# A change to a kernel

A Trainium2 kernel in Tile. Each change is traced through the code before it is run; then its result is given, and at the end why.

## The inputs

From the reference program:

~~~python
D_MODEL = 1024
BATCH = 1
SEQ = 256
DEPTH = 1
HEAD_DIM = 64
N_HEADS_MOBA = 8
N_HEADS_SB = 8
MOBA_WIDTH = N_HEADS_MOBA * HEAD_DIM
SB_WIDTH = N_HEADS_SB * HEAD_DIM
N_BRANCHES = 2
IN_WIDTH = 3 * MOBA_WIDTH + 3 * SB_WIDTH + N_BRANCHES * D_MODEL
MOBA_BLOCK = 256
MOBA_TOPK = 3
MOBA_Q_CHUNK = 16
SB_Q_BLOCK = 128
D_FF = 2816
CONV_WIDTH = 3
REL_BUCKETS = 32
REL_MAX_DIST = 128
NORM_EPS = 1e-6
NEG_INF = -1e30
DEPTH_2 = 2
GRID_W = 64
CTX_LEN = 256
EPS = 1e-6
A_WIDTH = D_MODEL // 2
A_CONV_W = 31
B_GROUPS = 4
B_WIDTH = D_MODEL // 2
B_GROUP_DIM = B_WIDTH // B_GROUPS
C_WIDTH = D_MODEL // 2
C_CONV_W = 3
N_Q_HEADS = (D_MODEL // 2) // HEAD_DIM
N_KV_HEADS = max(N_Q_HEADS // 4, 1)
Q_GROUP = N_Q_HEADS // N_KV_HEADS
ATT_WIDTH = N_Q_HEADS * HEAD_DIM
KV_WIDTH = N_KV_HEADS * HEAD_DIM
WINDOW = 128
BLOCK = 128
ROPE_BASE = 10000.0
NEG_INF_2 = -1e30
EVEN_IN = 3 * A_WIDTH + 2 * B_WIDTH
EVEN_MIX = A_WIDTH + B_WIDTH
ODD_MIX = C_WIDTH + ATT_WIDTH
def setup_inputs(seed=0):
    out = dict(first_inputs(seed))
    for name, value in second_inputs(seed + 1).items():
        if name != "x":
            out[name + "_2"] = value
    return out
def setup_inputs(seed=0):
    import zlib
    import numpy as np
    out = dict(_drawn_inputs(seed))
    spreads = {}
    factors = {'b_conv': 4.628,
     'ctx_2': 16.248,
     'c_ctx_2': 7.575,
     'e_norm_2': 8.0,
     'e_b_mod_2': 5.238,
     'e_a_conv_b_2': 8.0,
     'e_a_ln_g_2': 8.0,
     'e_a_ln_b_2': 8.0,
     'e_a_pw_b_2': 8.0,
     'o_norm_2': 7.673,
     'o_b_mod_2': 3.637,
     'o_sink_2': 8.0,
     'final_norm_2': 8.43}
    for name, (base, spread) in spreads.items():
        noise = np.random.default_rng([zlib.crc32(name.encode()), seed]).standard_normal(out[name].shape)
        drawn = base * np.exp(spread * noise) if base else spread * noise
        out[name] = __import__('jax').numpy.asarray(drawn.astype(out[name].dtype))
    for name, factor in factors.items():
        out[name] = (out[name] * factor).astype(out[name].dtype)
    return out
~~~

## The kernel

This version passes the check below. Parts that the changes do not touch are left out, as marked.

~~~python
import math
from contextlib import ExitStack, nullcontext
import numpy as np
import concourse.bass as bass
import concourse.tile as tile
from concourse import mybir
from concourse._compat import with_exitstack
F = mybir.dt.float32
R = mybir.dt.float32r
AF = mybir.ActivationFunctionType
ALU = mybir.AluOpType
PSUM = bass.MemoryType.PSUM
DRAM = bass.MemoryType.DRAM
T = 256
D = 1024
DFF = 2816
KW = {"schedule_with_timeline_sim": True}
NEG = -1e30
EPS = 1e-6
BIG = 13
def _bucket(n):
    n_f = np.maximum(n, 16).astype(np.float32)
    large = 16 + (np.log(n_f / np.float32(16)) / np.float32(math.log(8.0)) * np.float32(16)).astype(np.int32)
    return np.where(n < 16, n, np.minimum(large, 31))
def shape_constants():
    f = np.float32
    p = np.arange(128)
    eye = np.eye(128, dtype=f)
    tri = (p[:, None] >= p[None, :]).astype(f)
    ones = np.ones((128, 128), f)
    swap = np.zeros((128, 128), f)
    swap[p, p ^ 16] = 1.0
    stick = np.where(p[:, None] < p[None, :], 0.0, NEG).astype(f)
# ... lines 34 to 38 left out
    sel[:, 4] = 1.0 / (32 * D)
    sel[:, 5] = 1.0 / (32 * 512)
    k_0 = np.concatenate([eye, sel, ones], axis=1).astype(f)
    k_a = np.concatenate([tri, swap, stick, z, stick], axis=1).astype(f)
    i = np.arange(384)
    n = 255 - i
    hot = np.zeros((32, 384), f)
    hot[_bucket(np.maximum(n, 0)), i] = (n >= 0).astype(f)
    pad = np.where(n >= 0, 0.0, NEG).astype(f)
    k_b = np.concatenate([hot, np.repeat(pad[None], 32, 0)], axis=1).astype(f)
    t = np.arange(T)
    ang = 2.0 * np.pi * ((t[:, None] * t[None, :]) % T) / T
    cs = np.concatenate([np.cos(ang), np.sin(ang)], axis=1) / 16.0
    k_c = cs.reshape(2, 128, 512).transpose(1, 0, 2).reshape(128, 1024).astype(f)
    ang = 2.0 * np.pi * ((p[:, None] * p[None, :]) % 128) / 128
    k_d = (np.concatenate([np.cos(ang), -np.sin(ang)], axis=1) / math.sqrt(128.0)).astype(f)
    inv = np.power(f(10000.0), -np.arange(16, dtype=f) / f(16))
    pos = np.stack([t // 64, t % 64]).astype(f)
    d = p % 64
    a = pos[d // 32] * inv[d % 16][:, None]
    sgn = np.where((d % 32) < 16, -1.0, 1.0).astype(f)[:, None]
    k_e = np.concatenate([np.cos(a), np.sin(a) * sgn], axis=1).astype(f)
    m1 = np.where(p[None, :] >= p[:, None], 0.0, NEG).astype(f)
    m0 = np.where(p[None, :] <= p[:, None], 0.0, NEG).astype(f)
    k_f = np.concatenate([m1, z, z, z, m0, z, z], axis=1).astype(f)
    return {"k_0": k_0, "k_a": k_a, "k_b": k_b, "k_c": k_c, "k_d": k_d, "k_e": k_e, "k_f": k_f}
class Parts:
    def __init__(self, hi, lo, per):
        self.hi, self.lo, self.per = hi, lo, per
    def h(self, k):
        return self.hi[k // self.per][:, k % self.per]
    def l(self, k):
        return self.lo[k // self.per][:, k % self.per]
    def hs(self, k, n):
        return self.hi[k // self.per][:, k % self.per : k % self.per + n]
    def ls(self, k, n):
        return self.lo[k // self.per][:, k % self.per : k % self.per + n]
@with_exitstack
def whole(ctx: ExitStack, tc: tile.TileContext, I, out):
    nc = tc.nc
    V, S, PE, G, Q = nc.vector, nc.scalar, nc.tensor, nc.gpsimd, nc.sync
    cp = ctx.enter_context(tc.tile_pool(name="cp", bufs=1))
    wp = ctx.enter_context(tc.tile_pool(name="wp", bufs=4))
    bp = ctx.enter_context(tc.tile_pool(name="bp", bufs=BIG))
    xp = ctx.enter_context(tc.tile_pool(name="xp", bufs=4))
    tp = ctx.enter_context(tc.tile_pool(name="tp", bufs=6))
    up = ctx.enter_context(tc.tile_pool(name="up", bufs=2))
    sp = ctx.enter_context(tc.tile_pool(name="sp", bufs=8))
    mm = ctx.enter_context(tc.tile_pool(name="mm", bufs=3, space=PSUM))
    at = ctx.enter_context(tc.tile_pool(name="at", bufs=4, space=PSUM))
    sm = ctx.enter_context(tc.tile_pool(name="sm", bufs=1, space=PSUM))
    dp = ctx.enter_context(tc.tile_pool(name="dp", bufs=1, space=DRAM))
    uid = [0]
    def nm(s):
        uid[0] += 1
        return f"{s}_{uid[0]}"
    def big(shape, dt=F, s="b"):
        return bp.tile(shape, dt, tag="b4", name=nm(s))
    def tmp(shape, dt=F, s="t"):
        return tp.tile(shape, dt, tag="t2", name=nm(s))
    def tmp3(shape, s="t3", dt=F):
        return tp.tile(shape, dt, tag="t3", name=nm(s), bufs=4)
    def tmpw(shape, s):
        return tp.tile(shape, F, tag="ws", name=nm(s), bufs=3)
    def small(n, s="s"):
        return sp.tile([128, n], F, tag=f"s{n}", name=nm(s))
    wide = [False, 0]
    def bank(s="ps"):
        if wide[0]:
            wide[1] += 1
            if wide[1] % 2:
                return abank(s)
        return mm.tile([128, 512], F, tag="mm", name=nm(s))
    def abank(s="pa"):
        return at.tile([128, 512], F, tag="at", name=nm(s))
    def two(ap):
        return ap.rearrange("p (a b) -> p a b", a=2)
    def blocks(ap):
        return ap.rearrange("p a (b c) -> p (a b) c", c=128)
    def reverse(ap):
        return blocks(ap)[:, :, ::-1]
    pos = {}
    vT = {}
    def r128(ap):
        return ap.rearrange("(n p) -> n p", p=128)
    def vrows(tl, specs, key, q=None):
        r = 0
        for name, ap in specs:
            n = ap.shape[0]
            (q or G).dma_start(tl[r : r + n, :], ap)
            pos[name] = (key, r)
            r += n
        return r
    def vtrans(key, tl, n):
        ps = abank()
        PE.transpose(ps[:, :n], tl[:n, :], eye[:n, :n])
        o = cp.tile([128, n], F, tag=f"vT{key}", name=f"vT{key}")
        V.tensor_copy(o, ps[:, :n])
        vT[key] = o
    def col(name, i, n=1):
        k, r = pos[name]
        return vT[k][:, r + i : r + i + n]
    k0 = cp.tile([128, 262], F, tag="k0", name="k0")
    eye, sel, ones = k0[:, 0:128], k0[:, 128:134], k0[:, 134:262]
    c_rows = tmp([8, 128], s="cr")
    Q.dma_start(c_rows, r128(I["c"][0]))
    Q.dma_start(k0, I["k_0"])
    def tokens(src, s):
        t = [big([128, D], s=s) for _ in range(2)]
        for a in range(2):
            Q.dma_start(t[a], src[0, 128 * a : 128 * a + 128, :])
        return t
    x_in = tokens(I["x"], "xin")
    last, newest = [None], [None]
    def load(src, nk, ncol):
        raw = wp.tile([128, 2048], F, tag="raw", name=nm("raw"))
        v = raw[:, : nk * ncol].rearrange("p (k c) -> p k c", k=nk)
        Q.dma_start(v, src.rearrange("(k p) c -> p k c", p=128))
        return v
    def split(v, k, c, after=None):
        h = wp.tile([128, k, c], R, tag="wh", name=nm("wh"))
        l = wp.tile([128, k, c], R, tag="wl", name=nm("wl"))
        S.copy(h, v)
        with tc.issue_after(after) if after else nullcontext():
            last[0] = V.tensor_tensor(l, v, h.bitcast(F), op=ALU.subtract).ins
        return h, l
    def split_to(src, hv, lv):
        S.copy(hv, src)
        V.tensor_tensor(lv, src, hv.bitcast(F), op=ALU.subtract)
    def parts(k, s, new=big):
        nt = -(-k // 4)
        return Parts([new([128, 4, 256], R, s + "h") for _ in range(nt)],
                     [new([128, 4, 256], R, s + "l") for _ in range(nt)], 4)
    def stream(s):
        return parts(8, s, lambda shape, dt, s: xp.tile(shape, dt, tag="x", name=nm(s)))
    cz1 = cp.tile([128, 8, 32], F, tag="cz1", name="cz1")
    cz2 = cp.tile([128, 8, 32], F, tag="cz2", name="cz2")
    G.memset(cz1, 0.0)
    G.memset(cz2, 0.0)
    nhalf = cp.tile([128, 4], F, tag="nhalf", name="nhalf")
    G.memset(nhalf, -0.5)
    def silu_cols(cols_ap, n, dsts):
        th = small(n, "th")
        S.activation(th, cols_ap, AF.Tanh, scale=0.5)
        V.scalar_tensor_tensor(th, th, 1.0, cols_ap, op0=ALU.add, op1=ALU.mult)
        for i, d in enumerate(dsts):
            V.tensor_scalar(d, th[:, 8 * i : 8 * i + 8], 0.5, None, op0=ALU.mult)
    ps = abank()
# ... lines 187 to 189 left out
    pending = []
    def flush():
        while pending:
            pending.pop(0)()
    def mod_done(dst, cps, kind, bname, g, i0, n):
        bc = col(bname, i0, n)
        if kind == "sc":
            V.scalar_tensor_tensor(dst, cps, 1.0, bc, op0=ALU.add, op1=ALU.add)
            V.tensor_tensor(dst, dst, col(g, i0 % 8, n), op=ALU.mult)
        else:
            V.tensor_tensor(dst, cps, bc, op=ALU.add)
            if kind == "half":
                V.tensor_scalar(dst, dst, 0.5, None, op0=ALU.mult)
    wa, we, wo = I["w_ada"][0], I["e_w_mod_2"][0], I["o_w_mod_2"][0]
    todo = []
    for w, cz, off, b, kind, g, outs in (
# ... lines 206 to 215 left out
        ts = [cp.tile([128, 8], F, tag=nm("mc"), name=nm("mc")) for _ in outs]
# ... lines 217 to 220 left out
    def mod_products(cz, raws, early=False):
        ps = sm.tile([128, 512], F, tag="sm", name=nm("psm"))
        for k in range(4):
            for q in range(4):
                kk = 4 * (q % 2) + k
                PE.matmul(ps[32 * q : 32 * q + 32, 0:128], cz[:, kk, :], raws[q // 2][:, kk, :],
                          start=k == 0, stop=k == 3, tile_position=(0, 32 * q))
        ms = tmp([128, 128], s="msb")
        (V.tensor_copy if early else S.copy)(ms, ps[:, 0:128])
        return ms
    def mod_load():
        spec = todo.pop(0)
        o0 = spec[2] + 256 * spec[3]
        loaded.append((spec, load(spec[0][:, o0 : o0 + 256], 8, 256)))
    def mod_mul():
        (w, cz, off, i, b, kind, g, outs, ts), raw = loaded.pop(0)
        ms = mod_products(cz, [raw[:, :, 0:128], raw[:, :, 128:256]])
        def finish():
            pc = abank("pmc")
            PE.matmul(pc[:, 0:4], ms, sel[:, 0:4], start=True, stop=True)
            cps = pc[:, 0:4].rearrange("p (q s) -> p q s", s=2)
            for j, o in enumerate(outs):
                mod_done(ts[j][:, 2 * i : 2 * i + 2], cps[:, :, j], kind, b, g, off // 128 + 2 * i, 2)
                if i == 3:
                    cols[o] = ts[j]
        pending.append(finish)
    def fill(n, limit=99):
        for _ in range(n):
            flush()
            if loaded:
                mod_mul()
            if todo and n_todo - len(todo) < limit:
                mod_load()
    def need(name):
        flush()
        while name not in cols:
            fill(1)
            flush()
    def transposed(xin, xT):
        for k2 in range(4):
            ps = abank()
            for j in range(2):
                for a in range(2):
                    k = 2 * k2 + j
                    PE.transpose(ps[:, 256 * j + 128 * a : 256 * j + 128 * a + 128],
                                 xin[a][:, 128 * k : 128 * k + 128], eye)
            if k2 % 2:
                S.copy(xT[:, 2 * k2 : 2 * k2 + 2, :], two(ps))
            else:
                V.tensor_copy(xT[:, 2 * k2 : 2 * k2 + 2, :], two(ps))
    def rstd_tokens(xin):
        ss = small(2, "ss")
        for a in range(2):
            junk = big([128, D], s="junk")
            S.activation(junk, xin[a], AF.Square, accum_out=ss[:, a : a + 1])
        V.tensor_scalar(ss, ss, 1.0 / D, EPS, op0=ALU.mult, op1=ALU.add)
        r = small(2, "rstd")
        G.tensor_tensor(r, ss, nhalf[:, 0:2], op=ALU.pow)
        return r
    class Sums:
        def __init__(self, n, m=1):
            self.ps = abank()
            self.n, self.m = n, m
            self.i = [0] * m
            self.late = []
        def later(self, sl, w=0):
            self.late.append((sl, w))
        def catch_up(self):
            for sl, w in self.late:
                self.add(sl, w)
            self.late = []
        def add(self, sl, w=0):
            i = self.i[w]
            g = i % 4
            PE.matmul(self.ps[32 * g : 32 * g + 32, 256 * w : 256 * w + 256], ones[:, 0:32], sl,
                      start=w == 0 and i < 4, stop=i >= self.n - 4, tile_position=(0, 32 * g),
                      skip_group_check=True)
            self.i[w] += 1
        def result(self, s):
            self.catch_up()
            w = 256 * self.m
            part = tmp([128, 512], s="part")
            S.copy(part[:, :w], self.ps[:, :w])
            ps = abank()
            for t in range(2 * self.m):
                PE.matmul(ps[:, t : t + 1], part[:, 128 * t : 128 * t + 128], sel[:, s : s + 1],
                          start=t == 0, stop=True, skip_group_check=True)
            return ps[:, 0 : 2 * self.m]
    def plain_squares(c, xT, sums):
        sq = tmp([128, 256], s="sq")
        S.activation(sq, xT[:, c], AF.Square)
        sums.later(sq)
    def rstd_of(mean_sq, n=2):
        ve = small(n, "ve")
        V.tensor_scalar(ve, mean_sq, EPS, None, op0=ALU.add)
        r = small(n, "rstd")
        G.tensor_tensor(r, ve, nhalf[:, 0:n], op=ALU.pow)
        return r
    def spread(r):
        ps = abank()
        dg = tmp([128, 2, 128], s="dg")
        V.tensor_tensor(dg, eye[:, None, :].to_broadcast([128, 2, 128]), r[:, :, None].to_broadcast([128, 2, 128]),
                        op=ALU.mult)
        PE.matmul(ps[:, 0:256], ones, dg.rearrange("p a b -> p (a b)"), start=True, stop=True)
        return ps[:, 0:256]
    def modulated(xT, rb, A, B, X, ks=range(8)):
        for k in ks:
            u = tmp([128, 256], s="um")
            V.scalar_tensor_tensor(u, xT[:, k], A[:, k : k + 1], rb, op0=ALU.mult, op1=ALU.mult)
            S.activation(X.h(k), u, AF.Identity, bias=B[:, k : k + 1])
            newest[0] = V.scalar_tensor_tensor(X.l(k), u, B[:, k : k + 1], X.h(k).bitcast(F), op0=ALU.add,
                                               op1=ALU.subtract).ins
    def mac_b(dst, h, l, c, X, k, kk, first, last):
        wh, wl = h[:, kk, c : c + 128], l[:, kk, c : c + 128]
        PE.matmul(dst, wh, X.h(k), start=first, stop=False, skip_group_check=True)
        PE.matmul(dst, wh, X.l(k), start=False, stop=False, skip_group_check=True)
        PE.matmul(dst, wl, X.h(k), start=False, stop=last, skip_group_check=True)
    def proj_b(src, nk, Xs, evac, hook=None):
        ncol = src.shape[1]
        wid = min(512 if nk == 4 else 256, ncol)
        kc = min(nk, 8)
        ns = len(Xs)
        for c in range(0, ncol, wid):
            raws = [(k0_, min(kc, nk - k0_)) for k0_ in range(0, nk, kc)]
            pss = None
            for k0_, kn in raws:
                rv = load(src[128 * k0_ : 128 * (k0_ + kn), c : c + wid], kn, wid)
                per = min(1024 // kc, wid)
                if pss is None:
                    pss = [bank() for _ in range(wid // 128 * ns // 2)]
                for s0 in range(0, wid, per):
                    h, l = split(rv[:, :, s0 : s0 + per], kn, per)
                    for j in range(per // 128):
                        ct = s0 // 128 + j
                        for kk in range(kn):
                            k = k0_ + kk
                            for i, X in enumerate(Xs):
                                u = ct * ns + i
                                dst = pss[u // 2][:, 256 * (u % 2) : 256 * (u % 2) + 256]
                                mac_b(dst, h, l, 128 * j, X, k, kk, k == 0 and u % 2 == 0, k == nk - 1)
                        if k0_ + kn == nk and (ns == 2 or ct % 2 == 1):
                            evac(c // 128 + ct, pss[(ct * ns + ns - 1) // 2])
                if hook:
                    hook()
    def proj_a(src, Xs, evac, hook=None):
        pss = [bank() for _ in range(2)] + [abank() for _ in range(2 * len(Xs) - 2)]
        for c in range(2):
            raw = load(src[512 * c : 512 * c + 512, :], 4, 512)
            for s in range(2):
                h, l = split(raw[:, 2 * s : 2 * s + 2, :], 2, 512)
                for kk in range(2):
                    mac_a(pss, Xs, h[:, kk], l[:, kk], 4 * c + 2 * s + kk)
            if hook:
                hook()
        for i, p in enumerate(pss):
            evac(i, p)
    def mac_a(pss, Xs, wh, wl, k):
        for i, p in enumerate(pss):
            X, t0 = Xs[i // 2], 128 * (i % 2)
            xh, xl = X.h(k)[:, t0 : t0 + 128], X.l(k)[:, t0 : t0 + 128]
            PE.matmul(p, xh, wh, start=k == 0, stop=False)
            PE.matmul(p, xl, wh, start=False, stop=False)
            PE.matmul(p, xh, wl, start=False, stop=k == 7)
    xT = cp.tile([128, 8, 256], F, tag="xT", name="xT")
    X = stream("xm")
    A_m = cp.tile([128, 8], F, tag="A_m", name="A_m")
    B_m = cp.tile([128, 8], F, tag="B_m", name="B_m")
    win = I["w_in"][0]
    v0, v1 = tmp([128, 128], s="v0"), tmp([128, 128], s="v1")
    def ada_load(k):
        res = []
        for i in range(2):
            t = tmp3([128, 8, 128], "ada")
            c0 = 1024 * i + 128 * k
            Q.dma_start(t, wa[:, c0 : c0 + 128].rearrange("(k p) c -> p k c", p=128))
            res.append(t)
        return res
    def ada_use(k, ms):
        ps = abank()
        PE.matmul(ps[:, 0:4], ms, sel[:, 0:4], start=True, stop=True)
        mod_done(B_m[:, k : k + 1], ps[:, 0:1], "sh", "b_ada", None, k, 1)
        mod_done(A_m[:, k : k + 1], ps[:, 2:3], "sc", "b_ada", "g_mix", 8 + k, 1)
        modulated(xT, rb, A_m, B_m, X, [k])
    def win_load(k):
        r0, r1 = 128 * k, 128 * (k + 1)
        return load(win[r0:r1, 0:1024], 1, 1024), load(win[r0:r1, 1024:1536], 1, 512)
    def win_qk(k):
        h, l = hl[k][0]
        for ct in range(8):
            mac_b(acc_q[ct // 2][:, 256 * (ct % 2) : 256 * (ct % 2) + 256], h, l, 128 * ct, X, k, 0,
                  k == 0 and ct % 2 == 0, k == 7)
            if k == 7 and ct % 2 == 1:
                o, i = (qa if ct < 4 else ka_)[:, ct % 4 - 1 : ct % 4 + 1, :], two(acc_q[ct // 2])
                if ct < 4:
                    V.tensor_scalar(reverse(o), blocks(i), 0.125, None, op0=ALU.mult)
                else:
                    V.tensor_copy(o, i)
    def win_v(k):
        h, l = hl[k][1]
        mac_a(acc_v, [X], h[:, 0], l[:, 0], k)
    nb = vrows(v0, [("b_ada", r128(I["b_ada"][0])), ("g_mix", r128(I["g_mix"][0]))], 0, Q)
    n1 = vrows(v1, [
        ("c2", r128(I["c_2"][0])), ("cx", r128(I["c_ctx_2"])),
        ("g_ffn", r128(I["g_ffn"][0])), ("e_norm", r128(I["e_norm_2"][0])), ("o_norm", r128(I["o_norm_2"][0])),
        ("e_b", r128(I["e_b_mod_2"][0])), ("g_final", r128(I["g_final"])),
    ], 5)
    ada, wins, ms, hl = {}, {}, {}, {}
    def split_win(k, after=None):
        v, w = wins[k]
        hl[k] = split(v, 1, 1024, after), split(w, 1, 512, after)
    ada[0] = ada_load(0)
    wins[0] = win_load(0)
# ... lines 433 to 437 left out
    ms[0] = mod_products(cz1, ada[0], True)
    V.tensor_copy(rb, rbp)
    ada_use(0, ms[0])
    split_win(0, newest[0])
    acc_q = [bank() for _ in range(3)] + [abank()]
    acc_v = [abank() for _ in range(2)]
    for i in range(8):
        if i == 7:
            va = big([128, 2, 512], s="va")
            qa = big([128, 4, 256], s="qa")
            ka_ = big([128, 4, 256], s="ka")
        if i + 1 < 8:
            ada[i + 1] = ada_load(i + 1)
            wins[i + 1] = win_load(i + 1)
            ms[i + 1] = mod_products(cz1, ada[i + 1])
        win_qk(i)
        if i + 1 < 8:
            ada_use(i + 1, ms[i + 1])
            split_win(i + 1)
        win_v(i)
        if i == 3:
            ka = cp.tile([128, 640], F, tag="ka", name="ka")
            Q.dma_start(ka, I["k_a"])
            tri, swap, stick = ka[:, 0:128], ka[:, 128:256], ka[:, 256:640]
            kb = big([32, 768], s="kb")
            Q.dma_start(kb, I["k_b"])
            rl = sp.tile([8, 32], F, tag="rl", name="rl", bufs=1)
            Q.dma_start(rl, I["rel_bias"])
            ps = abank()
            PE.transpose(ps[:32, :8], rl, eye[:8, :8])
            rlT = sp.tile([32, 8], F, tag="rlT", name="rlT", bufs=1)
            V.tensor_copy(rlT, ps[:32, :8])
            ps = abank()
            PE.matmul(ps[:8, :384], rlT, kb[:, 0:384], start=True, stop=True)
            bz = tmp([8, 384], s="bz")
            V.tensor_tensor(bz, ps[:8, :384], kb[:8, 384:768], op=ALU.add)
            dr = dp.tile([8, 384], F, tag="dr", name="dr")
            Q.dma_start(dr, bz)
        if i == 5:
            hk = [big([128, 4, 256], s="hk") for _ in range(2)]
            for j in range(2):
                Q.dma_start(hk[j], bass.AP(tensor=dr.tensor, offset=dr.offset + 4 * 384 * j,
                                           ap=[[1, 128], [384, 4], [1, 256]]))
        if i == 1:
            vtrans(5, v1, n1)
            silu_cols(vT[5][:, 0:16], 16, [cz2[:, :, 0], cz2[:, :, 1]])
    for i in range(2):
        S.copy(va[:, i], acc_v[i])
    cT = cp.tile([128, 8, 256], F, tag="cT", name="cT")
    c_in = tokens(I["ctx_2"], "cin")
    rbc = cp.tile([128, 256], F, tag="rbc", name="rbc")
    def qk_proj(c0, scale, s, n):
        o = big([128, 4, 256], s=s)
        def ev(ct, ps):
            V.tensor_scalar(o[:, ct - 1 : ct + 1, :], two(ps), scale, None, op0=ALU.mult)
        proj_b(win[:, c0 : c0 + 512], 8, [X], ev, hook=lambda: (run(moba, 1), fill(n, 8)))
        return o
    def pv_pair(hp, v, pT, X_o, rev=False):
        ps = abank()
        for j in range(2):
            hc = 128 * hp + 64 * j
            PE.matmul(ps[64 * j : 64 * j + 64, 0:256], v[:, 0, hc : hc + 64], pT[:, j, 0:256],
                      start=True, stop=False, tile_position=(0, 64 * j), skip_group_check=True)
        for j in range(2):
            hc = 128 * hp + 64 * j
            PE.matmul(ps[64 * j : 64 * j + 64, 128:256], v[:, 1, hc : hc + 64], pT[:, j, 256:384],
                      start=False, stop=True, tile_position=(0, 64 * j), skip_group_check=True)
        src, h, l = ps[:, None, 0:256], X_o.hs(hp, 1), X_o.ls(hp, 1)
        split_to(*((reverse(src), blocks(h), blocks(l)) if rev else (src, h, l)))
    XA = parts(4, "oa")
    def moba_1(hp):
        qp = [abank(), abank()]
        for j in range(2):
# ... lines 511 to 533 left out
    def moba_2(hp, s):
        pT = tmp3([128, 2, 384], "pT")
        for j in range(2):
            ps = abank()
            b0 = 384 * j
            for d in (0, 128, 256):
                PE.transpose(ps[:, d : d + 128], s[:, b0 + d : b0 + d + 128], eye)
            S.copy(pT[:, j], ps[:, 0:384])
        pv_pair(hp, va, pT, XA, True)
    def steps(n, *stages):
        vals = [None] * n
        for i in range(n + len(stages) - 1):
            for d, f in enumerate(stages):
                if 0 <= i - d < n:
                    vals[i - d] = f(i - d, vals[i - d]) if d else f(i - d)
            yield
    def run(gen, n=999):
        for _ in range(n):
            if next(gen, 1) == 1:
                return
    def paced(gen, n):
        with tc.issue_after(last[0]):
            run(gen, n)
    moba = steps(4, moba_1, moba_2)
    run(moba, 1)
    qb = qk_proj(1536, 0.125, "qb", 1)
    transposed(c_in, cT)
    sums = Sums(8)
    for k in range(8):
        plain_squares(k, cT, sums)
    S.copy(rbc, spread(rstd_of(sums.result(4))))
    kb_ = qk_proj(2048, 1.0, "kb", 2)
    run(moba)
    vb = big([128, 2, 512], s="vb")
    proj_a(win[:, 2560:3072], [X], lambda i, ps: S.copy(vb[:, i], ps), hook=lambda: fill(2, 8))
    XB = parts(4, "ob")
    def stick_1(hp):
        zs = tmp3([128, 2, 384], "zs")
        for j in range(2):
            ps = abank()
            qh = qb[64 * j : 64 * j + 64, hp, :]
            kh = kb_[64 * j : 64 * j + 64, hp, :]
            PE.matmul(ps[:, 0:256], kh[:, 0:128], qh, start=True, stop=True, skip_group_check=True)
            PE.matmul(ps[:, 256:384], kh[:, 128:256], qh[:, 128:256], start=False, stop=True, skip_group_check=True)
            V.tensor_tensor(zs[:, j], ps[:, 0:384], stick, op=ALU.add)
        l = tmp3([128, 2, 384], "lg")
        S.activation(l, zs, AF.Abs)
        S.activation(l, l, AF.Exp, scale=-1.0)
        S.activation(l, l, AF.Ln, bias=1.0)
        V.scalar_tensor_tensor(l, zs, 0.0, l, op0=ALU.max, op1=ALU.add)
        return zs, l
    def stick_2(hp, zl):
        zs, l = zl
        for j in range(2):
            ps = abank()
            PE.matmul(ps[:, 0:256], tri, l[:, j, 0:256], start=True, stop=False, skip_group_check=True)
            PE.matmul(ps[:, 128:256], ones, l[:, j, 256:384], start=False, stop=True, skip_group_check=True)
            PE.matmul(ps[:, 256:384], tri, l[:, j, 256:384], start=False, stop=True, skip_group_check=True)
            V.tensor_tensor(zs[:, j], zs[:, j], ps[:, 0:384], op=ALU.subtract)
        S.activation(zs, zs, AF.Exp)
        return zs
    def stick_3(hp, zs):
        pv_pair(hp, vb, zs, XB)
    def put(key, specs):
        tl = tmp([128, 128], s="vr")
        vtrans(key, tl, vrows(tl, specs, key))
# ... lines 600 to 607 left out
    V.tensor_scalar(vT[4], vT[4], 0.5, None, op0=ALU.mult)
    need("sc_ec")
    XC = parts(8, "xc")
    modulated(cT, rbc, cols["sc_ec"], cols["sh_ec"], XC)
    ewin = I["e_w_in_2"][0]
    valc = big([128, 4, 256], s="valc")
    def ev_valc(ct, ps):
        V.tensor_copy(valc[:, ct - 1 : ct + 1, :], two(ps))
    tc.keep_in_program_order(S.preload_act_table_set("natural_log_exp_and_others"))
    sticks = steps(4, stick_1, stick_2, stick_3)
    run(sticks, 1)
    proj_b(ewin[:, 0:512], 8, [XC], ev_valc, hook=lambda: (run(sticks, 2), fill(2, 12)))
    run(sticks)
    def conv_glu(X, U, val, i, hook=None):
        c0 = 2 * i
        G.memset(U[:, c0 : c0 + 2, 0:15], 0.0)
        G.memset(U[:, c0 : c0 + 2, 271:286], 0.0)
        def ev(ct, ps):
            ct += c0
            t = tmp([128, 2, 256], s="ag")
            S.activation(t, two(ps), AF.Tanh, scale=0.5)
            V.scalar_tensor_tensor(U[:, ct - 1 : ct + 1, 15:271], t, 1.0, val[:, ct - 1 : ct + 1, :],
                                   op0=ALU.add, op1=ALU.mult)
        proj_b(ewin[:, 512 + 256 * i : 768 + 256 * i], 8, [X], ev, hook=hook)
    def conv_taps(U, cv, cs=range(4)):
        for c in cs:
            acc = cv[:, c]
            V.tensor_scalar(acc, U[:, c, 0:256], col("a_w", c), col("a_b", c), op0=ALU.mult, op1=ALU.add)
            yield
            for t in range(1, 31):
                V.scalar_tensor_tensor(acc, U[:, c, t : t + 256], col("a_w", 4 * t + c), acc,
                                       op0=ALU.mult, op1=ALU.add)
                yield
    def layer_norm(cv, LU):
        ps = abank()
# ... lines 643 to 646 left out
        sums = Sums(4)
# ... lines 648 to 661 left out
    XM = parts(8, "mix")
    Uc = up.tile([128, 4, 286], F, tag="u", name="Uc")
# ... lines 664 to 667 left out
        c0 = 256 * cg
        def tanh_to(t):
            return lambda ct, ps: S.activation(t, two(ps), AF.Tanh, scale=0.5)
        def ev_a(ct, ps):
            V.scalar_tensor_tensor(m, ta, 1.0, two(ps), op0=ALU.add, op1=ALU.mult)
        def ev_b(ct, ps):
            V.scalar_tensor_tensor(tb, tb, 1.0, two(ps), op0=ALU.add, op1=ALU.mult)
            V.tensor_tensor(tb, tb, m, op=ALU.add)
            split_to(tb, XM.hs(2 * cg, 2), XM.ls(2 * cg, 2))
# ... lines 677 to 685 left out
    need("gt_m")
    def residual(xT, gate, sums, squares):
        def ev(ct, ps):
            sums.catch_up()
            for j in range(2):
                c = ct - 1 + j
                V.scalar_tensor_tensor(xT[:, c], ps[:, 256 * j : 256 * j + 256], gate[:, c : c + 1], xT[:, c],
                                       op0=ALU.mult, op1=ALU.add)
                squares(c, xT, sums)
        return ev
    sums = Sums(8)
    proj_b(I["w_out"][0], 8, [XM], residual(xT, cols["gt_m"], sums, plain_squares), hook=lambda: fill(1, 20))
    need("sc_f")
    X = stream("xf")
# ... lines 700 to 703 left out
    XH = parts(22, "hf")
    wup = I["w_up"][0]
    def conv3(c0, ps, dst):
        for j in range(2):
            c = c0 + j
            p = ps[:, 256 * j : 256 * j + 256]
            S.activation(dst[:, j], p, AF.Identity, scale=col("w_c2", c), bias=col("b_conv", c))
            V.scalar_tensor_tensor(dst[:, j, 1:], p[:, :-1], col("w_c1", c), dst[:, j, 1:],
                                   op0=ALU.mult, op1=ALU.add)
            V.scalar_tensor_tensor(dst[:, j, 2:], p[:, :-2], col("w_c0", c), dst[:, j, 2:],
                                   op0=ALU.mult, op1=ALU.add)
    def up_pair(i):
        val = tmp([128, 2, 256], s="val")
        def ev_gt(ct, ps):
            gt = tmp([128, 2, 256], s="gate")
            conv3(22 + 2 * i, ps, gt)
            S.activation(gt, gt, AF.Gelu_apprx_tanh)
            V.tensor_tensor(gt, gt, val, op=ALU.mult)
            split_to(gt, XH.hs(2 * i, 2), XH.ls(2 * i, 2))
        proj_b(wup[:, 256 * i : 256 * i + 256], 8, [X], lambda ct, ps: conv3(2 * i, ps, val))
        proj_b(wup[:, DFF + 256 * i : DFF + 256 * i + 256], 8, [X], ev_gt, hook=lambda: (paced(ctaps, 1), fill(1, 26)))
# ... lines 725 to 727 left out
    sums = Sums(8, 2)
    def both_squares(c, xT, sums):
        sq = tmp([128, 2, 256], s="sq")
        S.activation(sq[:, 0], xT[:, c], AF.Square)
        S.activation(sq[:, 1], xT[:, c], AF.Square, scale=col("g_final", c))
        for w in range(2):
            sums.later(sq[:, w], w)
# ... lines 735 to 742 left out
    Ag = cp.tile([128, 8], F, tag="Ag", name="Ag")
    V.tensor_tensor(Ag, cols["sc_e"], col("g_final", 0, 8), op=ALU.mult)
    X = stream("xe")
    rb2 = spread(r12[:, 2:4])
    modulated(xT, rb2, Ag, cols["sh_e"], X)
    LC = parts(4, "lc")
# ... lines 749 to 762 left out
        ps = abank()
# ... lines 764 to 769 left out
    Ux = up.tile([128, 4, 286], F, tag="u", name="Ux")
# ... lines 771 to 774 left out
    XC = parts(8, "xc")
    modulated(cT, rbc, cols["sc_ec"], cols["sh_ec"], XC)
    cvx = big([128, 4, 256], s="cvx")
    xtaps = conv_taps(Ux, cvx)
    def silu_gate(c0):
        sg = [big([128, 2, 512], s="sg") for _ in range(2)]
        def ev(ct, ps):
            o = sg[ct // 2][:, ct % 2]
            S.activation(o, ps, AF.Silu)
        proj_b(ewin[:, c0 : c0 + 512], 8, [X, XC], ev, hook=lambda: (paced(xtaps, 14), fill(1, 36)))
        return sg
# ... lines 786 to 791 left out
    YC, Y = (Parts([None, big([128, 4, 256], R, s + "h")], [None, big([128, 4, 256], R, s + "l")], 4)
# ... lines 793 to 797 left out
        ps = bank()
# ... lines 799 to 809 left out
    def fourier_2(i, v):
# ... lines 811 to 821 left out
        if g % 2:
            P = (Y, YC)[s]
# ... lines 824 to 827 left out
    def own(P, s):
        P.hi[0], P.lo[0] = big([128, 4, 256], R, s + "h"), big([128, 4, 256], R, s + "l")
    def pointwise(L, P, s):
        def ev(ct, ps):
            t = tmp([128, 2, 256], s="ya")
            for j in range(2):
                c = ct - 1 + j
                V.scalar_tensor_tensor(t[:, j], ps[:, 256 * j : 256 * j + 256], col("pw_b", c),
                                       sga[c // 2][:, c % 2, 256 * s : 256 * s + 256], op0=ALU.add, op1=ALU.mult)
            split_to(t, P.hs(ct - 1, 2), P.ls(ct - 1, 2))
        proj_b(I["e_a_pw_w_2"][0], 4, [L], ev)
# ... lines 839 to 844 left out
    LX = parts(4, "lx")
# ... lines 846 to 851 left out
    XK = parts(8, "xk")
    modulated(cT, spread(rstd_of(sums_c.result(4))), cols["sc_oc"], cols["sh_oc"], XK)
    sums_x = Sums(8)
    proj_b(I["e_w_out_2"][0], 8, [Y], residual(xT, cols["gt_e"], sums_x, plain_squares), hook=lambda: fill(1, 38))
    XO = stream("xo")
    modulated(xT, spread(rstd_of(sums_x.result(4))), cols["sc_o"], cols["sh_o"], XO)
    win = I["o_w_in_2"][0]
    rope = big([128, 512], s="rope")
    Q.dma_start(rope, I["k_e"])
    msk = big([128, 896], s="msk")
    Q.dma_start(msk, I["k_f"])
    sink = small(8, "sink")
    so = I["o_sink_2"]
    Q.dma_start(sink, bass.AP(tensor=so.tensor, offset=so.offset, ap=[[0, 128], [1, 8]]))
    def roped(raw, dst, n):
        ps = abank()
        w = n * 256
        PE.matmul(ps[:, :w], swap, raw, start=True, stop=True)
        cs = rope[:, None, 0:256].to_broadcast([128, n, 256])
        sn = rope[:, None, 256:512].to_broadcast([128, n, 256])
        t = tmp([128, n, 256], s="rt")
        V.tensor_tensor(t, ps[:, :w].rearrange("p (a b) -> p a b", a=n), sn, op=ALU.mult)
        V.tensor_tensor(dst, raw.rearrange("p (a b) -> p a b", a=n), cs, op=ALU.mult)
        V.tensor_tensor(dst, dst, t, op=ALU.add)
    def proj_perm(c0, evac):
        ps = None
        raws = [load(win[512 * half : 512 * half + 512, c0 : c0 + 512], 4, 512) for half in range(2)]
        for t in range(4):
            h = wp.tile([128, 8, 128], R, tag="wh", name=nm("wh"))
            l = wp.tile([128, 8, 128], R, tag="wl", name=nm("wl"))
# ... lines 882 to 903 left out
        ps = abank()
# ... lines 905 to 913 left out
    def ev_q(t, ps):
        raw = tmp([128, 512], s="qr")
        S.activation(raw, ps, AF.Copy, scale=0.125)
        roped(raw, qT[:, t - 1 : t + 1, :], 2)
# ... lines 918 to 923 left out
        ps = abank()
# ... lines 925 to 929 left out
        V.tensor_tensor_reduce(out=s, in0=ps, in1=mk, op0=ALU.add, op1=ALU.max, accum_out=m,
                               scale=1.0, scalar=-3e38)
        V.tensor_scalar(m, m, sink[:, h : h + 1], -1.0, op0=ALU.max, op1=ALU.mult)
        den, es = small(1, "wd"), small(1, "we")
        S.activation(s, s, AF.Exp, bias=m, accum_out=den)
        S.activation(es, sink[:, h : h + 1], AF.Exp, bias=m)
        V.tensor_tensor(den, den, es, op=ALU.add)
        V.reciprocal(den, den)
        V.tensor_scalar(s, s, den, None, op0=ALU.mult)
# ... lines 939 to 950 left out
        ps = abank()
# ... lines 952 to 960 left out
    def ev_cx(ct, ps):
        pc = up.tile([128, 2, 258], F, tag="u", name=nm("pc"))
        G.memset(pc[:, :, 0:1], 0.0)
        G.memset(pc[:, :, 257:258], 0.0)
        V.tensor_tensor(pc[:, :, 1:257], two(ps), ccs[:, ct - 1 : ct + 1, :], op=ALU.mult)
        for c in (ct - 1, ct):
            o, pv = cw[:, c], pc[:, c % 2]
            V.tensor_scalar(o, pv[:, 0:256], col("c_w", c), None, op0=ALU.mult)
            for t in (1, 2):
                V.scalar_tensor_tensor(o, pv[:, t : t + 256], col("c_w", 4 * t + c), o, op0=ALU.mult, op1=ALU.add)
    proj_b(win[:, 1024:1536], 8, [XO], ev_cx)
    def ev_cb(ct, ps):
        o = cw[:, ct - 1 : ct + 1, :]
        V.tensor_tensor(o, o, two(ps), op=ALU.mult)
    proj_b(win[:, 0:512], 8, [XO], ev_cb)
    Z = parts(8, "z")
    def ev_cg(ct, ps):
        t = tmp([128, 2, 256], s="cg")
        S.activation(t, two(ps), AF.Silu)
        V.tensor_tensor(t, t, cw[:, ct - 1 : ct + 1, :], op=ALU.mult)
        split_to(t, Z.hs(ct - 1, 2), Z.ls(ct - 1, 2))
    proj_b(win[:, 1536:2048], 8, [XO], ev_cg)
    def ev_ag(t, ps):
        s = tmp([128, 2, 256], s="sag")
        S.activation(s, two(ps), AF.Silu)
        V.tensor_tensor(s, s, att[:, t - 1 : t + 1, :], op=ALU.mult)
        split_to(s, Z.hs(3 + t, 2), Z.ls(3 + t, 2))
    proj_perm(2816, ev_ag)
    wout = I["o_w_out_2"][0]
    sums = Sums(8)
    gate = cols["gt_o"]
    ys = [[None, None], [None, None]]
    def turn(ct):
        f = ct // 4
        for a in range(2):
            if ct % 4 == 0:
                ys[f][a] = abank()
            PE.transpose(ys[f][a][:, 128 * (ct % 4) : 128 * (ct % 4) + 128], xT[:, ct, 128 * a : 128 * a + 128], eye)
        if ct == 3:
            for a in range(2):
                t = tmp([128, 512], s="y0")
                S.copy(t, ys[0][a])
                ys[0][a] = t
    for c in range(0, D, 256):
        raw = wp.tile([128, 8, 256], F, tag="raw", name=nm("raw"))
        Q.dma_start(raw[:, 0:4, :], wout[0:512, c : c + 256].rearrange("(k p) c -> p k c", p=128))
        for g in range(2):
            Q.dma_start(raw[64 * g : 64 * g + 64, 4:8, :],
                        wout[512 + 256 * g : 768 + 256 * g, c : c + 256].rearrange("(t d) c -> d t c", d=64))
        ps = bank()
# ... lines 1011 to 1032 left out
_INS = [
# ... lines 1034 to 1039 left out
def kernel(**inputs):
# ... lines 1041 to 1048 left out
    for n, a in given.items():
        arrays[f"in_{n}"] = a
        aps[n] = nc.dram_tensor(f"in_{n}", a.shape, _mybir.dt.from_np(a.dtype), kind="ExternalInput").ap()
    out = nc.dram_tensor("out_0_dram", (1, T, D), _mybir.dt.float32, kind="ExternalOutput").ap()
# ... lines 1053 to 1057 left out
~~~

## The check

Each version is built for the chip and then run in the instruction-level simulator with its race detector on. The run must end, and the outputs must be finite and agree with the reference within bounds. A version can fail by a data race, a semaphore race, a deadlock, NaN or inf, wrong values, a read of memory that it has not written, or a refusal by the build. The simulator fills memory that was never written with NaN and refuses most reads of bytes that still belong to an earlier tile. Tile gives a tile its slot at its first write; tiles of one tag take their slots in the order in which the code first writes them, while other ready work may be reordered; a deadlock over slots is found when the kernel is built.

## Change 1, to the kernel above

~~~diff
--- before.py
+++ after.py
@@ -18,6 +18,7 @@
 NEG = -1e30
 EPS = 1e-6
 BIG = 13
+RLD, REL, HK = 2, 4, 5
 def _bucket(n):
     n_f = np.maximum(n, 16).astype(np.float32)
     large = 16 + (np.log(n_f / np.float32(16)) / np.float32(math.log(8.0)) * np.float32(16)).astype(np.int32)
@@ -39,7 +40,7 @@
     sel[:, 4] = 1.0 / (32 * D)
     sel[:, 5] = 1.0 / (32 * 512)
     k_0 = np.concatenate([eye, sel, ones], axis=1).astype(f)
-    k_a = np.concatenate([tri, swap, stick, z, stick], axis=1).astype(f)
+    k_a = np.concatenate([tri, stick, z, stick], axis=1).astype(f)
     i = np.arange(384)
     n = 255 - i
     hot = np.zeros((32, 384), f)
@@ -57,7 +58,7 @@
     d = p % 64
     a = pos[d // 32] * inv[d % 16][:, None]
     sgn = np.where((d % 32) < 16, -1.0, 1.0).astype(f)[:, None]
-    k_e = np.concatenate([np.cos(a), np.sin(a) * sgn], axis=1).astype(f)
+    k_e = np.concatenate([np.cos(a), np.sin(a) * sgn, swap], axis=1).astype(f)
     m1 = np.where(p[None, :] >= p[:, None], 0.0, NEG).astype(f)
     m0 = np.where(p[None, :] <= p[:, None], 0.0, NEG).astype(f)
     k_f = np.concatenate([m1, z, z, z, m0, z, z], axis=1).astype(f)
@@ -101,7 +102,7 @@
     def tmpw(shape, s):
         return tp.tile(shape, F, tag="ws", name=nm(s), bufs=3)
     def small(n, s="s"):
-        return sp.tile([128, n], F, tag=f"s{n}", name=nm(s))
+        return sp.tile([128, n], F, tag=f"s{n}", name=nm(s), bufs=8 if n < 8 else 2)
     wide = [False, 0]
     def bank(s="ps"):
         if wide[0]:
@@ -151,7 +152,7 @@
     x_in = tokens(I["x"], "xin")
     last, newest = [None], [None]
     def load(src, nk, ncol):
-        raw = wp.tile([128, 2048], F, tag="raw", name=nm("raw"))
+        raw = wp.tile([128, 2048], F, tag="raw", name=nm("raw"), bufs=5)
         v = raw[:, : nk * ncol].rearrange("p (k c) -> p k c", k=nk)
         Q.dma_start(v, src.rearrange("(k p) c -> p k c", p=128))
         return v
@@ -335,7 +336,11 @@
         PE.matmul(dst, wh, X.h(k), start=first, stop=False, skip_group_check=True)
         PE.matmul(dst, wh, X.l(k), start=False, stop=False, skip_group_check=True)
         PE.matmul(dst, wl, X.h(k), start=False, stop=last, skip_group_check=True)
-    def proj_b(src, nk, Xs, evac, hook=None):
+    def run(gen, n=9999):
+        for _ in range(n):
+            if next(gen, 1) == 1:
+                return
+    def gen_b(src, nk, Xs, evac, hook=None):
         ncol = src.shape[1]
         wid = min(512 if nk == 4 else 256, ncol)
         kc = min(nk, 8)
@@ -358,11 +363,16 @@
                                 u = ct * ns + i
                                 dst = pss[u // 2][:, 256 * (u % 2) : 256 * (u % 2) + 256]
                                 mac_b(dst, h, l, 128 * j, X, k, kk, k == 0 and u % 2 == 0, k == nk - 1)
+                            if kk < kn - 1:
+                                yield
                         if k0_ + kn == nk and (ns == 2 or ct % 2 == 1):
                             evac(c // 128 + ct, pss[(ct * ns + ns - 1) // 2])
+                        yield
                 if hook:
                     hook()
-    def proj_a(src, Xs, evac, hook=None):
+    def proj_b(*a, **kw):
+        run(gen_b(*a, **kw))
+    def gen_a(src, Xs, evac, hook=None):
         pss = [bank() for _ in range(2)] + [abank() for _ in range(2 * len(Xs) - 2)]
         for c in range(2):
             raw = load(src[512 * c : 512 * c + 512, :], 4, 512)
@@ -370,10 +380,19 @@
                 h, l = split(raw[:, 2 * s : 2 * s + 2, :], 2, 512)
                 for kk in range(2):
                     mac_a(pss, Xs, h[:, kk], l[:, kk], 4 * c + 2 * s + kk)
+                    yield
             if hook:
                 hook()
         for i, p in enumerate(pss):
             evac(i, p)
+    def proj_a(*a, **kw):
+        run(gen_a(*a, **kw))
+    def weave(gen, *acts):
+        for n, *fs in acts:
+            run(gen, n)
+            for f in fs:
+                f()
+        run(gen)
     def mac_a(pss, Xs, wh, wl, k):
         for i, p in enumerate(pss):
             X, t0 = Xs[i // 2], 128 * (i % 2)
@@ -406,9 +425,14 @@
         return load(win[r0:r1, 0:1024], 1, 1024), load(win[r0:r1, 1024:1536], 1, 512)
     def win_qk(k):
         h, l = hl[k][0]
+        dst = [acc_q[ct // 2][:, 256 * (ct % 2) : 256 * (ct % 2) + 256] for ct in range(8)]
         for ct in range(8):
-            mac_b(acc_q[ct // 2][:, 256 * (ct % 2) : 256 * (ct % 2) + 256], h, l, 128 * ct, X, k, 0,
-                  k == 0 and ct % 2 == 0, k == 7)
+            w = h[:, 0, 128 * ct : 128 * ct + 128]
+            PE.matmul(dst[ct], w, X.h(k), start=k == 0 and ct % 2 == 0, stop=False, skip_group_check=True)
+            PE.matmul(dst[ct], w, X.l(k), start=False, stop=False, skip_group_check=True)
+        for ct in range(8):
+            PE.matmul(dst[ct], l[:, 0, 128 * ct : 128 * ct + 128], X.h(k), start=False, stop=k == 7,
+                      skip_group_check=True)
             if k == 7 and ct % 2 == 1:
                 o, i = (qa if ct < 4 else ka_)[:, ct % 4 - 1 : ct % 4 + 1, :], two(acc_q[ct // 2])
                 if ct < 4:
@@ -441,57 +465,62 @@
     split_win(0, newest[0])
     acc_q = [bank() for _ in range(3)] + [abank()]
     acc_v = [abank() for _ in range(2)]
-    for i in range(8):
-        if i == 7:
-            va = big([128, 2, 512], s="va")
-            qa = big([128, 4, 256], s="qa")
-            ka_ = big([128, 4, 256], s="ka")
-        if i + 1 < 8:
-            ada[i + 1] = ada_load(i + 1)
-            wins[i + 1] = win_load(i + 1)
-            ms[i + 1] = mod_products(cz1, ada[i + 1])
-        win_qk(i)
-        if i + 1 < 8:
-            ada_use(i + 1, ms[i + 1])
-            split_win(i + 1)
-        win_v(i)
-        if i == 3:
-            ka = cp.tile([128, 640], F, tag="ka", name="ka")
-            Q.dma_start(ka, I["k_a"])
-            tri, swap, stick = ka[:, 0:128], ka[:, 128:256], ka[:, 256:640]
-            kb = big([32, 768], s="kb")
-            Q.dma_start(kb, I["k_b"])
-            rl = sp.tile([8, 32], F, tag="rl", name="rl", bufs=1)
-            Q.dma_start(rl, I["rel_bias"])
-            ps = abank()
-            PE.transpose(ps[:32, :8], rl, eye[:8, :8])
-            rlT = sp.tile([32, 8], F, tag="rlT", name="rlT", bufs=1)
-            V.tensor_copy(rlT, ps[:32, :8])
-            ps = abank()
-            PE.matmul(ps[:8, :384], rlT, kb[:, 0:384], start=True, stop=True)
-            bz = tmp([8, 384], s="bz")
-            V.tensor_tensor(bz, ps[:8, :384], kb[:8, 384:768], op=ALU.add)
-            dr = dp.tile([8, 384], F, tag="dr", name="dr")
-            Q.dma_start(dr, bz)
-        if i == 5:
-            hk = [big([128, 4, 256], s="hk") for _ in range(2)]
-            for j in range(2):
-                Q.dma_start(hk[j], bass.AP(tensor=dr.tensor, offset=dr.offset + 4 * 384 * j,
-                                           ap=[[1, 128], [384, 4], [1, 256]]))
-        if i == 1:
-            vtrans(5, v1, n1)
-            silu_cols(vT[5][:, 0:16], 16, [cz2[:, :, 0], cz2[:, :, 1]])
+    with tc.manual_schedule(engines={PE.engine}):
+        for i in range(8):
+            if i == 7:
+                va = big([128, 2, 512], s="va")
+                qa = big([128, 4, 256], s="qa")
+                ka_ = big([128, 4, 256], s="ka")
+            if i + 1 < 8:
+                ada[i + 1] = ada_load(i + 1)
+                wins[i + 1] = win_load(i + 1)
+            if i == 0:
+                win_qk(0)
+            if i + 1 < 8:
+                ms[i + 1] = mod_products(cz1, ada[i + 1])
+            if i:
+                win_qk(i)
+            if i + 1 < 8:
+                ada_use(i + 1, ms[i + 1])
+                split_win(i + 1, newest[0])
+            win_v(i)
+            if i == RLD:
+                ka = tmpw([128, 512], "kap")
+                Q.dma_start(ka, I["k_a"])
+                tri, stick = ka[:, 0:128], ka[:, 128:512]
+                kb = big([32, 768], s="kb")
+                Q.dma_start(kb, I["k_b"])
+                rl = tmp([8, 32], s="rl")
+                Q.dma_start(rl, I["rel_bias"])
+            if i == REL:
+                ps = abank()
+                PE.transpose(ps[:32, :8], rl, eye[:8, :8])
+                rlT = tmp([32, 8], s="rlT")
+                V.tensor_copy(rlT, ps[:32, :8])
+                ps = abank()
+                PE.matmul(ps[:8, :384], rlT, kb[:, 0:384], start=True, stop=True)
+                bz = tmp([8, 384], s="bz")
+                V.tensor_tensor(bz, ps[:8, :384], kb[:8, 384:768], op=ALU.add)
+                dr = dp.tile([8, 384], F, tag="dr", name="dr")
+                Q.dma_start(dr, bz)
+            if i == HK:
+                hk = [big([128, 4, 256], s="hk") for _ in range(2)]
+                for j in range(2):
+                    Q.dma_start(hk[j], bass.AP(tensor=dr.tensor, offset=dr.offset + 4 * 384 * j,
+                                               ap=[[1, 128], [384, 4], [1, 256]]))
+            if i == 1:
+                vtrans(5, v1, n1)
+                silu_cols(vT[5][:, 0:16], 16, [cz2[:, :, 0], cz2[:, :, 1]])
     for i in range(2):
         S.copy(va[:, i], acc_v[i])
     cT = cp.tile([128, 8, 256], F, tag="cT", name="cT")
     c_in = tokens(I["ctx_2"], "cin")
     rbc = cp.tile([128, 256], F, tag="rbc", name="rbc")
-    def qk_proj(c0, scale, s, n):
+    def qk_proj(c0, scale, s):
         o = big([128, 4, 256], s=s)
         def ev(ct, ps):
             V.tensor_scalar(o[:, ct - 1 : ct + 1, :], two(ps), scale, None, op0=ALU.mult)
-        proj_b(win[:, c0 : c0 + 512], 8, [X], ev, hook=lambda: (run(moba, 1), fill(n, 8)))
-        return o
+        return o, gen_b(win[:, c0 : c0 + 512], 8, [X], ev)
     def pv_pair(hp, v, pT, X_o, rev=False):
         ps = abank()
         for j in range(2):
@@ -539,6 +568,8 @@
             for d in (0, 128, 256):
                 PE.transpose(ps[:, d : d + 128], s[:, b0 + d : b0 + d + 128], eye)
             S.copy(pT[:, j], ps[:, 0:384])
+        return pT
+    def moba_3(hp, pT):
         pv_pair(hp, va, pT, XA, True)
     def steps(n, *stages):
         vals = [None] * n
@@ -547,25 +578,33 @@
                 if 0 <= i - d < n:
                     vals[i - d] = f(i - d, vals[i - d]) if d else f(i - d)
             yield
-    def run(gen, n=999):
-        for _ in range(n):
-            if next(gen, 1) == 1:
-                return
     def paced(gen, n):
         with tc.issue_after(last[0]):
             run(gen, n)
-    moba = steps(4, moba_1, moba_2)
-    run(moba, 1)
-    qb = qk_proj(1536, 0.125, "qb", 1)
-    transposed(c_in, cT)
-    sums = Sums(8)
-    for k in range(8):
-        plain_squares(k, cT, sums)
-    S.copy(rbc, spread(rstd_of(sums.result(4))))
-    kb_ = qk_proj(2048, 1.0, "kb", 2)
-    run(moba)
+    def stages(*fs):
+        vals = {}
+        def at(d, i):
+            def f():
+                vals[i] = fs[d](i, vals[i]) if d else fs[d](i)
+            return f
+        return [lambda i, d=d: at(d, i) for d in range(len(fs))]
+    m1, m2, m3 = stages(moba_1, moba_2, moba_3)
+    f1 = lambda: fill(1, 8)
+    pe = {PE.engine}
+    with tc.manual_schedule(engines=pe):
+        m1(0)()
+        m1(1)()
+        f1()
+        qb, g = qk_proj(1536, 0.125, "qb")
+        weave(g, (4, f1), (6, m2(0)), (3, f1), (1, m3(0), m1(2)), (5, f1), (2, m2(1)), (4, m3(1), m1(3)), (3, f1))
+        transposed(c_in, cT)
+        sums = Sums(8)
+        for k in range(8):
+            plain_squares(k, cT, sums)
+        kb_, g = qk_proj(2048, 1.0, "kb")
+        weave(g, (2, f1, m2(2)), (4, m3(2)), (3, f1), (1, lambda: S.copy(rbc, spread(rstd_of(sums.result(4))))),
+              (4, f1, m2(3)), (4, m3(3)), (3, f1), (4, flush))
     vb = big([128, 2, 512], s="vb")
-    proj_a(win[:, 2560:3072], [X], lambda i, ps: S.copy(vb[:, i], ps), hook=lambda: fill(2, 8))
     XB = parts(4, "ob")
     def stick_1(hp):
         zs = tmp3([128, 2, 384], "zs")
@@ -614,10 +653,14 @@
     def ev_valc(ct, ps):
         V.tensor_copy(valc[:, ct - 1 : ct + 1, :], two(ps))
     tc.keep_in_program_order(S.preload_act_table_set("natural_log_exp_and_others"))
-    sticks = steps(4, stick_1, stick_2, stick_3)
-    run(sticks, 1)
-    proj_b(ewin[:, 0:512], 8, [XC], ev_valc, hook=lambda: (run(sticks, 2), fill(2, 12)))
-    run(sticks)
+    s1, s2, s3 = stages(stick_1, stick_2, stick_3)
+    f2 = lambda: fill(1, 12)
+    with tc.manual_schedule(engines=pe):
+        s1(0)()
+        weave(gen_a(win[:, 2560:3072], [X], lambda i, ps: S.copy(vb[:, i], ps)),
+              (2, s1(1)), (2, f2), (1, s2(0)), (2, s2(1)))
+        weave(gen_b(ewin[:, 0:512], 8, [XC], ev_valc),
+              (2, s3(0), s1(2)), (4, s3(1), s1(3)), (4, f2), (4, s2(2)), (4, s2(3)), (4, s3(2)), (4, f2), (3, s3(3)))
     def conv_glu(X, U, val, i, hook=None):
         c0 = 2 * i
         G.memset(U[:, c0 : c0 + 2, 0:15], 0.0)
@@ -856,13 +899,14 @@
     XO = stream("xo")
     modulated(xT, spread(rstd_of(sums_x.result(4))), cols["sc_o"], cols["sh_o"], XO)
     win = I["o_w_in_2"][0]
-    rope = big([128, 512], s="rope")
+    rope = big([128, 640], s="rope")
     Q.dma_start(rope, I["k_e"])
     msk = big([128, 896], s="msk")
     Q.dma_start(msk, I["k_f"])
     sink = small(8, "sink")
     so = I["o_sink_2"]
     Q.dma_start(sink, bass.AP(tensor=so.tensor, offset=so.offset, ap=[[0, 128], [1, 8]]))
+    swap = rope[:, 512:640]
     def roped(raw, dst, n):
         ps = abank()
         w = n * 256
@@ -1002,7 +1046,7 @@
                 S.copy(t, ys[0][a])
                 ys[0][a] = t
     for c in range(0, D, 256):
-        raw = wp.tile([128, 8, 256], F, tag="raw", name=nm("raw"))
+        raw = wp.tile([128, 8, 256], F, tag="raw", name=nm("raw"), bufs=5)
         Q.dma_start(raw[:, 0:4, :], wout[0:512, c : c + 256].rearrange("(k p) c -> p k c", p=128))
         for g in range(2):
             Q.dma_start(raw[64 * g : 64 * g + 64, 4:8, :],
~~~

### Trace

1. Hunks in diff order:
   - Constants `RLD, REL, HK` are added.
   - `k_a` loses `swap` (640 to 512 columns) and `k_e` gains it (512 to 640).
   - `small` gets 2 slots for n of 8 or more, and `raw` gets 5 slots instead of 4.
   - `proj_b` and `proj_a` become generators `gen_b` and `gen_a`, with wrappers and `weave`.
   - `win_qk` issues all `wh` products first and the `wl` products after.
   - The eight-trip loop sits under `manual_schedule` for PE. `ka` moves to tag "ws", and `rl`, `rlT` to "t2".
   - moba is cut into three stages, woven with the qb and kb projections under a pinned PE order. The cT squares come into the pinned block, and their result moves into the kb weave.
   - The sticks are woven with the vb and valc projections, also pinned.
   - `rope` grows to 640 columns, and `swap` is its tail.

2. Constants: is every slice right? The new `k_a` is tri 128 + stick 128 + z 128 + stick 128 = 512. `ka[:, 128:512]` is the same 384-column stick as the old `ka[:, 256:640]`. `k_e` has 256 + 256 + 128 columns, and `rope[:, 512:640]` is swap. A `rope` row is 2560 bytes in a 4096-byte "b4" slot. The printed reader of `swap` is `roped`, defined right after the assignment, and the rope DMA writes those bytes first. This holds on the printed lines.

3. Space: one more `raw` is +8192 bytes. Against it, `ka` gives back 2560 and the small tiles some hundreds. Printed pools:
   - wp: 40960 + 32768 = 73728
   - bp: 53248
   - xp: 16384
   - t2: 12288
   - t3: 16384
   - up: 9152

   The sum is 181184. The cp tiles printed (k0 1048, cz 2048, nhalf 16, xT 8192, cT 8192, rbc 1024, A_m, B_m and Ag 96) add 20616, giving 201800. The ws width, the vT widths, the number of `mc` tiles and `rb` are left out. The Trainium skill puts usable SBUF near 208 KiB, that is 212992. With ws at 2048 bytes the sum stays near 211.8 thousand; with 3072 it would pass the limit. The total cannot be formed, so this stays an open risk.

4. `win_qk`: does the split order break accumulation? Start is set at k == 0 on the even ct only. For ct = 0 it clears the bank, then ct = 1 finds clear bits and overwrites its half. The `wl` products come after both and add. Evacuation at ct 1, 3, 5, 7 of k = 7 follows both halves' last products. The sums are the same.

5. PSUM in the loop: "mm" has 3 held by `acc_q`; "at" has 1 + 2 held, leaving one. `ada_use`, `vtrans` and the two REL tiles each use that one in turn, and a VectorE read frees it. At i = 0, `win_qk(0)` now comes before `mod_products`, which needs only `sm`. PE order makes progress here.

6. Stick stage, tag "t3", 4 slots: s1(0) and s1(1) take zs0, lg0, zs1, lg1. s2(0) and s2(1) end lg0 and lg1. s3(0) ends zs0 before s1(2), and s3(1) ends zs1 before s1(3). At most four are live. `vb` is evacuated when `gen_a` ends, before s3(0) reads it. In "b4", XA 2, qb, kb_, XC 4, vb, valc and XB 2 make 12 of 13. This fits.

7. moba weave: m2(0) precedes m1(2), and m2(1) precedes m1(3), so at most two score tiles are live if `moba_1` makes one. With `ka` holding a "ws" slot, two remain. The body of `moba_1` is left out.

8. The cT squares in the pinned block. Quoted: `for k in range(8): plain_squares(k, cT, sums)`. Each makes `sq = tmp([128, 256], s="sq")`, tag "t2", and `tp` has bufs=6. `sums.later(sq)` only stores the slice. The one reader of sq is `PE.matmul(..., ones[:, 0:32], sl, ...)` in `add`, reached only from `catch_up` in `result`. That call now stands in `(1, lambda: S.copy(rbc, spread(rstd_of(sums.result(4)))))`, the fourth act of the kb weave. Question: can 8 tiles wait in 6 slots? sq0 to sq5 can fill all six at most. sq6 needs sq0 released, and that needs PE's add of sq0. In the old order `result` followed the squares at once, so the adds could start after sq0. Everything now depends on what PE has in front of those adds.

9. PE's order between squares and adds, by the acts: two steps of g; f1 and m2(2); four steps and m3(2); three steps and f1; one step; then `result`. The fills in this block are numbered:
   - #1 after m1(1)
   - #2 to #5 in the qb weave
   - #6 and #7 in the two acts above
   - #8 and #9 later

   `fill(1, 8)` loads while fewer than 8 are loaded. Starting from nothing loaded, #1 loads, #2 to #8 multiply and load, and #9 multiplies the last. So #6 has an entry in `loaded` and runs `mod_mul`.

10. Fill #6: `flush` runs the finish of the `ms` made at #5, written before the squares, so it is ready. Then `mod_products` puts products into `sm`, and `ms = tmp([128, 128], s="msb")` is written by `S.copy`. That is tag "t2", and in code order its first write comes after sq0 to sq7. Tiles of one tag are first written in code order, so this `ms` cannot be written before sq6 and sq7 have slots.

11. Fill #7: `flush` runs `PE.matmul(pc[:, 0:4], ms, sel[:, 0:4], ...)` on the `ms` of #6. Under `tc.manual_schedule(engines=pe)` PE keeps the written order, so this matmul stands before the adds of `result`. The circle:
    - the finish matmul waits for `ms`;
    - `ms` waits for sq6 and sq7 to take their slots;
    - sq6 waits for sq0's release;
    - sq0's release waits for `add(sq0)`;
    - `add(sq0)` stands behind the finish matmul on PE.

    Does anything break it? The count of slots does not: with every one of the six free, sq6 still has none. m2, m3 and the projection steps read no sq. `catch_up` has no earlier call. The second product set into the single `sm` bank is held by the same copy. Nothing printed breaks it.

12. Could the initial `loaded` be different? Its creation is left out. `fill` and `need` are not called before this block on printed lines, and nine fills against limit 8 match loads at #1 to #8. Even with earlier loads, `loaded` would have to be empty at #6, and with a load at #5 it is not.

13. Weighing: the only certain fault is the slot circle of steps 8 to 11, present on every schedule that keeps PE's written order, and it is met when the kernel is built. Space (step 3) remains possible but not shown. The forecast is a deadlock over "t2" slots. The doubt left is how strictly the pinned order is applied.

Verdict before the run: it deadlocks (chance of passing: 11 in 100).

### Result

The version deadlocked.

~~~text
DeadlockException: Deadlock detected!
Tile pc_1368_9184 (needed by I-9185, InstMemset from kernel.py::1007) is waiting for a slot of tag 'u' of pool 'up' (bufs=2); all of that tag's slots are held by Uc_1958, Ux_6032.
Tile sq_242_1215 (needed by I-1216, InstActivation from kernel.py::312) is waiting for a slot of tag 't2' of pool 'tp' (bufs=6); all of that tag's slots are held by sq_236_1203, sq_237_1205, sq_238_1207, sq_239_1209, sq_240_1211, sq_241_1213.
Tile wh_324_1633 (needed by I-1635, InstTensorCopy from kernel.py::162) is waiting for a slot of tag 'wh' of pool 'wp' (bufs=4); all of that tag's slots are held by wh_257_1294, wh_278_1413, wh_284_1473, wh_318_1603.
Tile raw_327_1651 (needed by I-1652, InstDMACopy from kernel.py::157) is waiting for a slot of tag 'raw' of pool 'wp' (bufs=5); all of that tag's slots are held by raw_252_1256, raw_262_1326, raw_272_1390, raw_317_1601, raw_326_1649.
If the tiles on a line above must be live at the same time, raise bufs= for their tag or give some of them another tag.
  line 1097, in kernel: with _tile.TileContext(nc, **KW) as tc:
~~~

## Trying a fix

Steps 8 to 11 found it: `sq_242_1215` is the seventh square, and tag 't2' of `tp` (bufs=6) is full with `sq_236_1203` to `sq_241_1213`. The repair puts the adds of earlier squares ahead of fill #7's finish matmul in PE's written order.

~~~diff
--- before.py
+++ after.py
@@ -601,4 +601,5 @@
         sums = Sums(8)
         for k in range(8):
+            sums.catch_up()
             plain_squares(k, cT, sums)
         kb_, g = qk_proj(2048, 1.0, "kb")
~~~

Seven adds now precede the kb weave on PE, each needing only its own square, so one square waits for `result`. The sums bank in "at" is now held across m2(2), m3(2) and two fills, which need the other three banks only briefly, since `moba_1` has finished. No space is added. The stick weave was hidden by the deadlock and is the remaining risk; the message names no overflow. Chance of passing: 85 in 100.

The patched version passed the check.

The run confirms that the slot circle is gone, that the hidden stick weave passes and that the space total fits; the patched version was not run on a chip. It cures the fault but adds more order than needed: seven adds now stand before the first kb product on PE, where three would free enough slots for the last two squares and the `ms` of fill #6. `result` keeps its late place.

## Why change 1 failed

The deciding rule comes from the stated slot order: tiles of one tag are first written in code order, so a reader pinned on PE cannot wait for a later "t2" tile that gets its slot only after earlier ones are released, while the reads that release them stand behind it.

Before the change, `result` followed the squares at once and PE was not pinned, so no later "t2" tile stood between the squares and their adds.

On a chip. The build stops while the instructions are being ordered, so no program exists and nothing reaches a chip.

The trace in hindsight. The forecast was right. Steps 8 to 11 decided it, with the true circle. Step 12's doubt about left-out `loaded` is settled by the names: from `sq_243`, counting kb, raw, one bank, wh, wl, `pc`, `psm`, `msb` gives 251, so fill #6's load is `raw_252`, as printed; it did flush and multiply.

Step 3 is not supported at "With ws at 2048 bytes the sum stays near 211.8 thousand", nor at "with 3072 it would pass the limit": 201800 plus 3 × 2048 is 207944, and with 3072 it is 211016, below 212992; the rest was a guess at left-out tiles and an uncounted `sp`. The patched version shows that the space fits, since its repair leaves those sizes alone. Step 7 rested on the left-out `moba_1`.

To carry over. When an engine is pinned to written order and a consumer is moved later, count the tiles of its tag written before that consumer. Then check whether anything the pinned engine does in between needs a later tile of the same tag.
